# A change to a kernel

A Trainium2 kernel in raw Bass. Each change is traced through the code before it is run; then its result is given, and at the end why.

## The inputs

From the reference program:

~~~python
D_MODEL = 1024
BATCH = 1
SEQ = 1024
DEPTH = 1
CONV_WIDTH = 4
NORM_EPS = 1e-6
RWKV_HEADS = 4
D_A = D_MODEL // 4
RWKV_HEAD_DIM = D_A // RWKV_HEADS
RWKV_DECAY_LORA = 32
RWKV_AAA_LORA = 32
RWKV_GATE_LORA = 64
RWKV_GN_EPS = 64e-5
A_COLS = 3 * D_A + RWKV_DECAY_LORA + RWKV_AAA_LORA + RWKV_GATE_LORA
GDN_HEADS = 4
D_B = D_MODEL // 2
GDN_HEAD_DIM = D_B // GDN_HEADS
GDN_CHUNK = 64
B_COLS = 4 * D_B + 2 * GDN_HEADS
D_C = D_MODEL - D_A - D_B
LRU_BLOCKS = 4
LRU_BLOCK_DIM = D_C // LRU_BLOCKS
LRU_C = 8.0
C_COLS = 2 * D_C
D_MIX = D_A + D_B + D_C
N_IN = A_COLS + B_COLS + C_COLS
MOE_GROUPS = 4
MOE_EXPERTS_PER_GROUP = 8
MOE_EXPERTS = MOE_GROUPS * MOE_EXPERTS_PER_GROUP
MOE_TOP_K = 2
D_EXPERT = D_MODEL // 4
MOE_BLOCK = 128
kernel_name = 'hybrid_rwkv7_gdn_rglru_hmoe'
~~~

The reference program's inputs, by name, type and shape:

~~~text
x: float32 [1, 1024, 1024]
norm_mix: float32 [1, 1024]
norm_ffn: float32 [1, 1024]
norm_final: float32 [1024]
w_in: float32 [1, 1024, 3464]
w_out: float32 [1, 1024, 1024]
rwkv_mu: float32 [1, 896]
rwkv_w0: float32 [1, 256]
rwkv_w2: float32 [1, 32, 256]
rwkv_a0: float32 [1, 256]
rwkv_a2: float32 [1, 32, 256]
rwkv_g2: float32 [1, 64, 256]
rwkv_k_k: float32 [1, 256]
rwkv_k_a: float32 [1, 256]
rwkv_r_k: float32 [1, 4, 64]
rwkv_lnx_w: float32 [1, 256]
rwkv_lnx_b: float32 [1, 256]
gdn_conv_w: float32 [1, 4, 1536]
gdn_a_log: float32 [1, 4]
gdn_dt_bias: float32 [1, 4]
gdn_norm_w: float32 [1, 128]
lru_conv_w: float32 [1, 4, 256]
lru_conv_b: float32 [1, 256]
lru_w_a: float32 [1, 4, 64, 64]
lru_b_a: float32 [1, 256]
lru_w_x: float32 [1, 4, 64, 64]
lru_b_x: float32 [1, 256]
lru_lambda: float32 [1, 256]
moe_w_group: float32 [1, 1024, 4]
moe_b_group: float32 [1, 4]
moe_w_expert: float32 [1, 1024, 32]
moe_b_expert: float32 [1, 32]
moe_w_gate: float32 [1, 32, 1024, 256]
moe_w_up: float32 [1, 32, 1024, 256]
moe_w_down: float32 [1, 32, 256, 1024]
~~~

## The kernel

This version passes the check below. Parts that the changes do not touch are left out, as marked.

~~~python
from contextlib import ExitStack
import numpy as np
import concourse.bass as bass
from concourse import mybir
F32 = mybir.dt.float32
I32 = mybir.dt.int32
U32 = mybir.dt.uint32
ALU = mybir.AluOpType
ACT = mybir.ActivationFunctionType
AX = mybir.AxisListType.X
P = 128
T = 1024
D = 1024
NT = T // P
KT = D // P
HALF = 512
# ... lines 17 to 26 left out
NG = T // P
CR = 64
NCR = T // CR
E = 32
# ... lines 31 to 33 left out
NR = 4
# ... lines 35 to 45 left out
for _name, _cols in (("ident", P), ("ones", P), ("ones64", P), ("upper", P), ("below", P), ("low", P),
# ... lines 47 to 53 left out
def constants():
# ... lines 55 to 59 left out
    put("ident", i == j)
# ... lines 61 to 83 left out
LRU_AT = KT * 2 * DC
# ... lines 85 to 97 left out
class Build:
    def __init__(self, nc, ins, out, stop=None, dbg=None):
# ... lines 100 to 106 left out
        before = self.nc.snapshot_sems()
# ... lines 108 to 110 left out
    def con(self, name):
        a, n = CON[name]
        return self.cons[:, a:a + n]
# ... lines 114 to 125 left out
    def norm_stage(self):
        nc = self.nc
        with ExitStack() as c:
            x = self.sb(c, "x_in", [P, NT, D])
            sq = self.sb(c, "x_sq", [P, D])
            prow = self.sb(c, "par_rows_sb", [P, P])
            ss = self.sb(c, "x_ss", [P, NT])
            rs = self.sb(c, "x_rs", [P, NT])
# ... lines 134 to 149 left out
            def _(act):
                for half in range(2):
                    for i in range(4 * half, 4 * half + 4):
# ... lines 153 to 155 left out
                        act.activation(sq[:], x[:, i, :], ACT.Square, accum_out=ss[:, i:i + 1]).then_inc(s_ss, 1)
                    act.wait_ge(s_v, 2 * half + 2)
                    cols = slice(4 * half, 4 * half + 4)
                    act.activation(rs[:, cols], rs[:, cols], ACT.Sqrt).then_inc(s_rs, 1)
# ... lines 160 to 163 left out
            def _(dve):
                for half in range(2):
                    cols = slice(4 * half, 4 * half + 4)
                    dve.wait_ge(s_ss, 4 * half + 4)
                    dve.tensor_scalar(rs[:, cols], ss[:, cols], 1.0 / D, EPS, ALU.mult, ALU.add).then_inc(s_v, 1)
                    dve.wait_ge(s_v, 2 * half + 1)
                    dve.reciprocal(rs[:, cols], rs[:, cols]).then_inc(s_v, 1)
                    dve.wait_ge(s_rs, half + 1)
                    for i in range(4 * half, 4 * half + 4):
                        dve.tensor_scalar(x[:, i, :], x[:, i, :], rs[:, i:i + 1], None, ALU.mult).then_inc(s_xn, 1)
# ... lines 174 to 180 left out
            def _(pe):
                pe.wait_ge(s_par, 16)
                pe.wait_ge(s_con, 16)
                pe.transpose(self.bank[7][:, 0:NPAR], prow[0:NPAR, :], self.con("ident")[0:NPAR, 0:NPAR]).then_inc(s_par_t, 1)
                for t in range(2 * KT):
# ... lines 186 to 189 left out
                    for q in range(4):
                        ins = pe.transpose(self.bank[t % 6][:, q * P:(q + 1) * P],
                                           x[:, 4 * half + q, kt * P:(kt + 1) * P], self.con("ident"))
# ... lines 193 to 202 left out
    def lru_parts(self, c):
# ... lines 204 to 207 left out
        raw = self.arena[:, LRU_AT + 14 * T:LRU_AT + 14 * T + 2 * (3 + T)].rearrange("p (j t) -> p j t", j=2)
        v = self.sb(c, "lru_small", [P, 12, 2])
        S = {n: self.sem(c, "lru_" + n) for n in (
            "wz", "wg", "proj", "raw", "gelu", "conv", "gates", "sig", "spe", "spd", "act", "step", "init", "out")}
        def on_sync(sp):
            sp.wait_ge(S["wz"], 1)
            for g, name in enumerate(("lru_w_a", "lru_w_x")):
# ... lines 215 to 217 left out
        def on_pool(pool):
            pool.memset(wg[:], 0.0).then_inc(S["wz"], 1)
            pool.memset(raw[:, :, 0:3], 0.0).then_inc(S["init"], 1)
        def on_pe(pe):
            pe.wait_ge(self.w_lru_landed, 16 * KT)
            for m in range(4):
# ... lines 224 to 227 left out
                ins.then_inc(S["proj"], 1)
            pe.wait_ge(S["wg"], 16 * 8)
            pe.wait_ge(S["raw"], 4)
# ... lines 231 to 238 left out
        def on_act(act):
# ... lines 240 to 243 left out
            for m in range(2):
                act.wait_ge(S["proj"], m + 1)
                for half in range(2):
                    act.activation(raw[:, m, 3 + half * HALF:3 + (half + 1) * HALF], self.bank[2 * m + half][:],
                                   ACT.Copy).then_inc(S["raw"], 1)
            for m in range(2):
                act.wait_ge(S["proj"], m + 3)
# ... lines 251 to 269 left out
        def on_dve(dve):
# ... lines 271 to 294 left out
            dve.wait_ge(S["raw"], 4)
            dve.wait_ge(S["init"], 1)
            for j in range(2):
                taps = [self.parc("lru_conv", 4 * j + t) for t in range(4)]
                dve.tensor_scalar(xb[:, j, :], raw[:, j, 3:3 + T], taps[3], self.parc("lru_conv_b", j),
                                  ALU.mult, ALU.add).then_inc(S["conv"], 1)
                for t in (2, 1, 0):
                    dve.wait_ge(S["conv"], 4 * j + 3 - t)
                    dve.scalar_tensor_tensor(xb[:, j, :], raw[:, j, t:t + T], taps[t], xb[:, j, :],
# ... lines 304 to 318 left out
    def invert_pe(self, pe, W, S, lhs, upd, tur, ye, levels, final_turn, between=None):
        for lv in range(levels + (1 if final_turn else 0)):
            if lv == 1 and between:
                between()
            for g in range(2):
                W(pe, "i_upd", 2 * lv + g + 1)
                for q in range(4):
                    ins = pe.transpose(self.bank[g][:, q * P:(q + 1) * P], upd[:, 4 * g + q, :], self.con("ident"))
# ... lines 327 to 341 left out
    def invert_act(self, act, W, S, tur, ye, levels, final_turn, between=None):
# ... lines 343 to 362 left out
    def gdn_stage(self):
        nc = self.nc
        K = dict(w0=16, w1=16, w2=16, proj=3, raw=6, sil=3, sq=2, ss=4, ln=4, rs=2, qn=2, gcr=2, gr=8, ge=2, gm=4, trv=2, trk=2,
# ... lines 366 to 368 left out
        with ExitStack() as c:
            zw = self.sb(c, "gdn_work", [P, 18624])
            raw = self.sb(c, "gdn_raw", [P, 3, 3 + T])
# ... lines 372 to 395 left out
            sq = v3(r3, 2)
            upd, tur = (v3(r3[:, k * T:(k + 1) * T], NG) for k in range(2))
            qn, kn = (v3(carve(T), NG) for _ in range(2))
            kd, kbg, vb = (v3(carve(T), NG) for _ in range(3))
# ... lines 400 to 406 left out
            S = {n: self.sem(c, "gdn_" + n) for n in K}
# ... lines 408 to 411 left out
            def waits(h):
                return lambda eng, name, n: eng.wait_ge(S[name], h * K[name] + n)
            @block.sync
            def _(sp):
# ... lines 416 to 421 left out
                with sp.Fori(1, GH) as h:
                    for m in range(3):
                        waits(h - 1)(sp, "proj", m + 1)
# ... lines 425 to 427 left out
            def _(pool):
                low = self.con("low").unsqueeze(1).to_broadcast([P, 4, P])
                lows = self.con("low_strict").unsqueeze(1).to_broadcast([P, 4, P])
# ... lines 431 to 437 left out
            def _(pe):
# ... lines 439 to 456 left out
                pe.matmul(self.bank[6][:, 0:32], self.con("upper"), gl, start=True, stop=True)
                pe.matmul(self.bank[6][:, 32:64], self.con("ones"), gl, start=True, stop=True).then_inc(Z["pe"], 1)
                pe.wait_ge(Z["d"], 14)
                tiles = dict(raw=raw, sq=sq, qn=qn, kn=kn, cv=cv, glb=glb, am=am, nn=nn, upd=upd, tur=tur, ye=ye, vb=vb,
                             kd=kd, kbg=kbg, wt=wt, st=st, vn=vn, at=at, og=og, wqkv=wqkv)
                for m, b0 in enumerate((4, 6, 2)):
# ... lines 463 to 465 left out
                self.heads(pe, lambda h, last: self.gdn_pe(pe, waits(h), waits(h + 1), last, S, tiles))
            @block.scalar
            def _(act):
# ... lines 469 to 482 left out
                def raw_out(W, m):
                    W(act, "proj", m + 1)
                    for half in range(2):
                        act.activation(raw[:, m, 3 + half * HALF:3 + (half + 1) * HALF], self.bank[(4, 6, 2)[m] + half][:],
                                       ACT.Copy).then_inc(S["raw"], 1)
# ... lines 488 to 490 left out
                def body(h, last):
                    W, W1 = waits(h), waits(h + 1)
                    for m in range(2):
                        W(act, "sil", m + 1)
                        act.activation(sq[:, m, :], cv[:, m, :], ACT.Square).then_inc(S["sq"], 1)
                    for b in range(4):
                        W(act, "ss", b + 1)
                        act.activation(sq[:, b // 2, b % 2 * HALF:(b % 2 + 1) * HALF], self.bank[b][:], ACT.Ln, bias=EPS).then_inc(S["ln"], 1)
                    for m in range(2):
                        W(act, "ln", 2 * m + 2)
                        act.activation(sq[:, m, :], sq[:, m, :], ACT.Exp, scale=-0.5).then_inc(S["rs"], 1)
# ... lines 502 to 513 left out
                    if not last:
                        raw_out(W1, 0)
# ... lines 516 to 519 left out
                    if not last:
                        raw_out(W1, 1)
                        silu(W1, 0)
# ... lines 523 to 526 left out
                    if not last:
                        silu(W1, 1)
                        raw_out(W1, 2)
                for m in range(3):
                    raw_out(waits(0), m)
# ... lines 532 to 535 left out
            def _(dve):
# ... lines 537 to 552 left out
                zd(dve.tensor_tensor(sm[:, 5, :, :], sm[:, 4, :, :], scal[:, :, 0, :], ALU.subtract))
# ... lines 554 to 557 left out
                dve.memset(raw[:, :, 0:3], 0.0).then_inc(Z["pad"], 1)
                dve.wait_ge(Z["pad"], 1)
                tiles = dict(raw=raw, sq=sq, qn=qn, kn=kn, cv=cv, glb=glb, am=am, nn=nn, upd=upd, vb=vb, kd=kd, kbg=kbg,
# ... lines 561 to 565 left out
                self.heads(dve, lambda h, last: self.gdn_dve(dve, h, waits(h), waits(h + 1), last, S, tiles))
# ... lines 567 to 570 left out
    def gdn_project(self, pe, S, wqkv, m, b0, n):
        kt, half = n // 2, n % 2
        ins = pe.matmul(self.bank[b0 + half][:], wqkv[:, m, kt, :], self.hT[:, kt, half * HALF:(half + 1) * HALF],
                        start=kt == 0, stop=kt == KT - 1)
        if n == 2 * KT - 1:
            ins.then_inc(S["proj"], 1)
# ... lines 577 to 579 left out
    def gdn_conv(self, dve, W, S, t, m):
        cv, raw = t["cv"], t["raw"]
        W(dve, "raw", 2 * m + 2)
        dve.tensor_scalar(cv[:, m, :], raw[:, m, 3:3 + T], t["taps"][:, 4 * m + 3:4 * m + 4], None, ALU.mult).then_inc(S["conv"], 1)
        for k in (2, 1, 0):
            W(dve, "conv", 4 * m + 3 - k)
            dve.scalar_tensor_tensor(cv[:, m, :], raw[:, m, k:k + T], t["taps"][:, 4 * m + k:4 * m + k + 1], cv[:, m, :],
                                     ALU.mult, ALU.add).then_inc(S["conv"], 1)
    def gdn_pe(self, pe, W, W1, last, S, t):
        bank = self.bank
        ident = self.con("ident")
        col = lambda q: slice(q * P, (q + 1) * P)
        W(pe, "raw", 6)
        W(pe, "hs", 2)
        for g in range(2):
            for q in range(4):
                ins = pe.matmul(bank[4 + g][:, col(q)], t["glb"][:, 4 * g + q, :], self.con("upper"), start=True, stop=True)
            ins.then_inc(S["gcr"], 1)
        for b in range(4):
            W(pe, "sq", b // 2 + 1)
            pe.matmul(bank[b][:], self.con("ones"), t["sq"][:, b // 2, b % 2 * HALF:(b % 2 + 1) * HALF],
                      start=True, stop=True).then_inc(S["ss"], 1)
        W(pe, "qn", 2)
        for g in range(2):
            for q in range(4):
                ins = pe.transpose(bank[g][:, col(q)], t["kn"][:, 4 * g + q, :], ident)
            ins.then_inc(S["trk"], 1)
        for g in range(2):
            for q in range(4):
                k = t["kn"][:, 4 * g + q, :]
                ins = pe.matmul(bank[2 + g][:, col(q)], k, k, start=True, stop=True)
            ins.then_inc(S["kk"], 1)
        W(pe, "gr", 8)
        for g in range(2):
            for q in range(4):
                ins = pe.matmul(bank[4 + g][:, col(q)], t["qn"][:, 4 * g + q, :], t["kn"][:, 4 * g + q, :], start=True, stop=True)
            ins.then_inc(S["qk"], 1)
        W(pe, "sil", 3)
        for g in range(2):
            for q in range(4):
                ins = pe.transpose(bank[6 + g][:, col(q)], t["cv"][:, 2, (4 * g + q) * P:(4 * g + q + 1) * P], ident)
            ins.then_inc(S["trv"], 1)
        def scores_turn():
            W(pe, "kv", 6)
            for g in range(2):
                W(pe, "am", g + 1)
                for q in range(4):
                    ins = pe.transpose(bank[6 + g][:, col(q)], t["am"][:, 4 * g + q, :], ident)
# ... lines 628 to 630 left out
        for g in range(2):
            W(pe, "i_tur", 12 + g + 1)
            for q in range(4):
                ins = pe.matmul(bank[2 + g][:, col(q)], t["tur"][:, 4 * g + q, :], t["vb"][:, 4 * g + q, :], start=True, stop=True)
            ins.then_inc(S["u"], 1)
        for g in range(2):
            for q in range(4):
                ins = pe.matmul(bank[4 + g][:, col(q)], t["kbg"][:, 4 * g + q, :], t["tur"][:, 4 * g + q, :], start=True, stop=True)
# ... lines 639 to 641 left out
        if not last:
            W1(pe, "w0", 16)
        for i in range(NG):
            W(pe, "st", i + 1)
            pe.matmul(bank[6][:, 0:P], t["wt"][:, i, :], t["st"][:, i, :], start=True, stop=True).then_inc(S["ws"], 1)
            if not last:
# ... lines 648 to 650 left out
            if not last:
                self.gdn_project(pe, S, t["wqkv"], 0, 4, 2 * i + 1)
        for g in range(2):
            for q in range(4):
                ins = pe.matmul(bank[g][:, col(q)], t["qn"][:, 4 * g + q, :], t["st"][:, 4 * g + q, :], start=True, stop=True)
            ins.then_inc(S["qs"], 1)
            for q in range(4):
                ins = pe.matmul(bank[2 + g][:, col(q)], t["at"][:, 4 * g + q, :], t["vn"][:, 4 * g + q, :], start=True, stop=True)
            ins.then_inc(S["av"], 1)
        if not last:
            W(pe, "st", 9)
            W1(pe, "w1", 16)
# ... lines 663 to 665 left out
        for g in range(2):
            for q in range(4):
                ins = pe.transpose(bank[g][:, col(q)], t["og"][:, 4 * g + q, :], ident)
            ins.then_inc(S["ot"], 1)
        if not last:
            W1(pe, "w2", 16)
# ... lines 672 to 674 left out
    def gdn_dve(self, dve, h, W, W1, last, S, t):
        bank = self.bank
        four = lambda b: bank[b][:].rearrange("p (a b) -> p a b", a=4)
        grp = lambda a, g: a[:, 4 * g:4 * g + 4, :]
        hs, cv, raw = t["hs"], t["cv"], t["raw"]
# ... lines 680 to 684 left out
        for i in range(NG):
            W(dve, "gcr", i // 4 + 1)
            dve.tensor_scalar(t["e"][:, i, :], bank[4 + i // 4][:, i % 4 * P:(i % 4 + 1) * P], hs[:, 0, i:i + 1], 0.0,
                              ALU.subtract, ALU.max).then_inc(S["gr"], 1)
        flat8 = lambda a: a.rearrange("p a b -> p (a b)")
        for m, dst, scale in ((0, t["qn"], float(P) ** -0.5), (1, t["kn"], 1.0)):
            W(dve, "rs", m + 1)
            dve.scalar_tensor_tensor(flat8(dst), cv[:, m, :], scale, t["sq"][:, m, :], ALU.mult, ALU.mult).then_inc(S["qn"], 1)
# ... lines 693 to 697 left out
        dve.tensor_copy(t["upd"], self.con("ident").unsqueeze(1).to_broadcast([P, NG, P])).then_inc(S["i_init"], 1)
# ... lines 699 to 708 left out
        m0 = self.con("lev_low")[:, 0:P].bitcast(U32).unsqueeze(1).to_broadcast([P, 4, P])
# ... lines 710 to 713 left out
        for g in range(2):
            W(dve, "trv", g + 1)
            dve.tensor_tensor(grp(t["vb"], g), four(6 + g), wide(4, g), ALU.mult).then_inc(S["kv"], 1)
# ... lines 717 to 723 left out
        for i in range(NG):
            W(dve, "ws", i + 1)
            dve.tensor_tensor(t["vn"][:, i, :], t["u"][:, i, :], bank[6][:, 0:P], ALU.subtract).then_inc(S["vn"], 1)
# ... lines 727 to 739 left out
        dve.tensor_reduce(t["ssum"][:, 0, :], t["osq"], AX, ALU.add).then_inc(S["osq"], 1)
        W(dve, "osq", 2)
        dve.tensor_scalar(t["ssum"][:, 1, :], t["ssum"][:, 0, :], 1.0 / P, EPS, ALU.mult, ALU.add).then_inc(S["osq"], 1)
        if not last:
            self.gdn_taps(dve, h + 1, W1, S, t)
            self.gdn_conv(dve, W1, S, t, 0)
        W(dve, "ol", 2)
        dve.tensor_tensor(t["og"], t["osb"], t["ssum"][:, 2, :].unsqueeze(2).to_broadcast([P, NG, P]), ALU.mult).then_inc(S["og"], 1)
        W(dve, "og", 1)
        zh = t["zs"][:, bass.ds(h, 1), :, :].rearrange("p o i v -> p (o i) v")
        dve.tensor_tensor(t["og"], t["og"], zh, ALU.mult).then_inc(S["og"], 1)
        if not last:
            self.gdn_conv(dve, W1, S, t, 1)
# ... lines 753 to 759 stand in the diff
            f = lambda n, shape: self.sb(c, "rwkv_" + n, [P] + shape)
            used = [0]
            def g(*shape):
                n = int(np.prod(shape))
                a = self.arena[:, used[0]:used[0] + n]
                used[0] += n
                if len(shape) == 1:
                    return a
                names = "abc"[:len(shape)]
                return a.rearrange("p (%s) -> p %s" % (" ".join(names), " ".join(names)), **dict(zip(names, shape)))
            H = HALF
            NCH = H // CR
            w, lw, lot = f("w", [3, KT, P]), f("lora_w", [3, P]), f("lo", [T])
            raw, xs, pp, car = f("raw", [3, 1 + H]), g(3, H), f("par", [10]), f("carry", [3])
            sg, a, gs, rs, cs, ex, te = (g(H) for _ in range(7))
            pt, pin, pm, pe_ = (g(H) for _ in range(4))
            kk, k2, b, bon = (g(H) for _ in range(4))
            rm = f("reset", [H])
            kr = f("kap_r", [NCH, 2, P])
            ki, ni, vb, kh, nh = (g(NCH, P) for _ in range(5))
            vt, kht, nht = (g(NCH, P) for _ in range(3))
            ak, an = g(NCH, 2, P), g(NCH, 2, P)
            upd, tur, ye, us = f("upd", [NCH, P]), kh, nh, vb
# ... lines 783 to 785 left out
            lnx = f("lnx", [2])
            st = f("state", [NCH + 1, P])
            o, oc, osq = sg, ex, te
            S = {n: self.sem(c, "rwkv_" + n) for n in K}
# ... lines 790 to 793 left out
            col = lambda q: slice(q * P, (q + 1) * P)
            def waits(n):
                return lambda e, name, k: e.wait_ge(S[name], n * K[name] + k)
            def loops(eng, body):
                with eng.Fori(0, 3) as n:
                    body(n, n >> 1, n & 1, waits(n), waits(n + 1), False)
                body(3, 1, 1, waits(3), waits(4), True)
            lru_sync, lru_pool, lru_pe, lru_act, lru_dve = self.lru_parts(c)
            @block.sync
            def _(sp):
                lru_sync(sp)
                sp.dma_start(wlo[:], win[:, :, 3 * DA:3 * DA + P]).then_inc(Z["wl"], 16)
                sp.wait_ge(Z["lz"], 1)
                with sp.Fori(0, 2) as p:
                    for m in range(3):
# ... lines 809 to 815 stand in the diff
                lru_pool(pool)
                pool.memset(lw[:], 0.0).then_inc(Z["lz"], 1)
                pool.memset(lraw[:, 0:1], 0.0).then_inc(Z["init"], 1)
                pool.memset(rm[:], 1.0).then_inc(Z["init"], 1)
                pool.wait_ge(Z["init"], 2)
                pool.memset(rm[:].rearrange("p (c t) -> p c t", t=CR)[:, :, 0:1], 0.0).then_inc(Z["init"], 1)
                pool.memset(car[:], 0.0).then_inc(Z["init"], 1)
                pool.memset(st[:, NCH, :], 0.0).then_inc(Z["init"], 1)
            @block.tensor
            def _(pe):
                lru_pe(pe)
                pe.wait_ge(self.lru_sig, 8)
                pe.wait_ge(Z["wl"], 16)
                for kt in range(KT):
                    for half in range(2):
                        ins = pe.matmul(bank[6 + half][:], wlo[:, kt, :], self.hT[:, kt, half * H:(half + 1) * H],
                                        start=kt == 0, stop=kt == KT - 1)
                ins.then_inc(Z["lp"], 1)
                def project(n, k):
                    m, kt = k // KT, k % KT
# ... lines 836 to 841 stand in the diff
                pe.wait_ge(Z["w"], 96)
                for k in range(3 * KT):
                    project(0, k)
                pe.wait_ge(Z["lt"], 2)
                low_rank(0)
# ... lines 847 to 862 stand in the diff
                        W(pe, "bd", 2 * s + 12)
                        for g in range(4):
                            bk = (6, 7, 0, 1, 2, 3, 4, 5)[4 * s + g]
                            if bk < 6:
                                W(pe, "tokv", bk + 1) if bk < 2 else W(pe, "tok", bk - 1)
                            for q in range(2):
                                i = 2 * g + q
                                ins = pe.matmul(bank[bk][:, q * 256:(q + 1) * 256], src[:, i, :],
                                                kr[:, i, :, :].rearrange("p a b -> p (a b)"), start=True, stop=True)
                            ins.then_inc(S["sc"], 1)
                    W(pe, "am", 8)
                    self.invert_pe(pe, W, S, an[:, :, 0, :], upd, tur, ye, 5, False)
                    W(pe, "i_upd", 12)
                    W(pe, "m0", 1)
                    if not last:
                        pe.wait_ge(Z["w"], ((n + 1) >> 1) * 96 + 96)
                    for i in range(NCH):
# ... lines 880 to 883 left out
                        if not last:
                            project(n + 1, 2 * i)
                        W(pe, "rh", i + 1)
                        pe.matmul(bank[7][:, 0:P], upd[:, i, :], rhs[:, i % 2, :], start=True, stop=True).then_inc(S["c2"], 1)
                        pe.matmul(bank[0][:, 0:P], kht[:, i, :], vt[:, i, :], start=True, stop=False)
                        W(pe, "u", i + 1)
                        pe.matmul(bank[0][:, 0:P], nht[:, i, :], us[:, i, :], start=False, stop=True).then_inc(S["c3"], 1)
                        if not last:
                            project(n + 1, 2 * i + 1)
                    for g in range(2):
                        for q in range(4):
                            i = 4 * g + q
                            pe.matmul(bank[1 + g][:, col(q)], st[:, i, :], kr[:, i, 1, :], start=True, stop=False)
# ... lines 897 to 905 stand in the diff
                        W(pe, "st", 8)
# ... lines 907 to 912 stand in the diff
            def _(act):
                lru_act(act)
                act.wait_ge(self.lru_out, 1)
                act.wait_ge(Z["lp"], 1)
                for half in range(2):
                    act.activation(lraw[:, 1 + half * H:1 + (half + 1) * H], bank[6 + half][:], ACT.Copy).then_inc(Z["lr"], 1)
                act.wait_ge(Z["ld"], 2)
                act.activation(lot[0:32, :], lot[0:32, :], ACT.Tanh).then_inc(Z["lt"], 1)
                act.activation(lot[64:128, :], lot[64:128, :], ACT.Sigmoid).then_inc(Z["lt"], 1)
                def raw_out(W, m):
# ... lines 923 to 929 stand in the diff
                key_squares(waits(0))
                def body(n, p, hf, W, W1, last):
                    W(act, "pp", 1)
                    for m, dst in enumerate((sg, a)):
                        W(act, "lo", m + 1)
                        act.activation(dst[:], bank[m][:], ACT.Sigmoid, bias=pp[:, 3 + m:4 + m]).then_inc(S["sg"], 1)
                    W(act, "lo", 3)
                    act.activation(gs, bank[2][:], ACT.Copy).then_inc(S["sg"], 1)
                    W(act, "ss", 1)
                    act.activation(rs, bank[6][:], ACT.Ln, bias=EPS).then_inc(S["ln"], 1)
                    W(act, "ln", 1)
                    act.activation(rs, rs, ACT.Exp, scale=-0.5).then_inc(S["rs"], 1)
                    W(act, "ex", 2)
                    act.activation(pt, cs, ACT.Exp, scale=-EM05).then_inc(S["px"], 1)
                    act.activation(pin, cs, ACT.Exp, scale=EM05).then_inc(S["px"], 1)
                    act.activation(pm, ex, ACT.Exp, scale=-EM05).then_inc(S["px"], 1)
                    act.activation(pe_, te, ACT.Exp, scale=-EM05).then_inc(S["px"], 1)
                    for s, dst in ((1, kht), (2, nht)):
                        for g in range(2):
                            W(act, "tr", 2 * s + g + 1)
                            act.activation(dst[:, 4 * g:4 * g + 4, :].rearrange("p a b -> p (a b)"), bank[2 * s + g][:],
                                           ACT.Copy).then_inc(S["tok"], 1)
                    self.invert_act(act, W, S, tur, ye, 5, False)
                    for i in range(NCH):
                        W(act, "c1", i + 1)
                        act.activation(rhs[:, i % 2, :], bank[6][:, 0:P], ACT.Copy).then_inc(S["rh"], 1)
# ... lines 956 to 962 stand in the diff
                    W(act, "vl", 1)
# ... lines 964 to 969 stand in the diff
            def _(dve):
                lru_dve(dve)
                dve.wait_ge(Z["init"], 5)
                dve.wait_ge(Z["lr"], 2)
                dve.tensor_tensor(lot[:], lraw[:, 0:T], lraw[:, 1:1 + T], ALU.subtract).then_inc(Z["ld"], 1)
                dve.wait_ge(Z["ld"], 1)
                dve.scalar_tensor_tensor(lot[:], lot[:], self.parc("mu_lo"), lraw[:, 1:1 + T], ALU.mult, ALU.add).then_inc(Z["ld"], 1)
                dve.wait_ge(Z["lt"], 2)
                ch = lambda x: x.rearrange("p (c t) -> p c t", t=CR)
# ... lines 979 to 1006 stand in the diff
                    dve.tensor_tensor(ex, cs, sg, ALU.subtract).then_inc(S["ex"], 1)
                    c3 = cs.rearrange("p (c t) -> p c t", t=CR)
                    dve.tensor_tensor(te.rearrange("p (c t) -> p c t", t=CR), c3[:, :, CR - 1:CR].to_broadcast([P, NCH, CR]),
                                      c3, ALU.subtract).then_inc(S["ex"], 1)
                    W(dve, "kp", 2)
                    dve.scalar_tensor_tensor(k2, k2, 1.0, xs[:, 1, :], ALU.add, ALU.mult).then_inc(S["kp"], 1)
                    W(dve, "kp", 3)
                    dve.scalar_tensor_tensor(b, xs[:, 0, :], pp[:, 7:8], k2, ALU.mult, ALU.mult).then_inc(S["rk"], 1)
                    W(dve, "rs", 1)
                    dve.tensor_tensor(kk, kk, rs, ALU.mult).then_inc(S["kp"], 1)
                    W(dve, "bs", 1)
                    dve.tensor_tensor(bon, bank[7][:], xs[:, 2, :], ALU.mult).then_inc(S["bon"], 1)
                    W(dve, "kp", 4)
                    dve.tensor_tensor(b, kk, a, ALU.mult).then_inc(S["kp"], 1)
                    W(dve, "kp", 5)
                    W(dve, "px", 4)
                    plus, minus = self.con("half"), self.con("nhalf")
                    for dst, src, sign, dec in ((kh, k2, plus, pe_), (nh, b, minus, pe_), (kr[:, :, 0, :], kk, plus, pm),
                                                (kr[:, :, 1, :], xs[:, 0, :], plus, pt), (ki, k2, plus, pin), (ni, b, minus, pin)):
                        for g in range(2):
                            dve.scalar_tensor_tensor(dst[:, :, g * CR:(g + 1) * CR], ch(src), sign[:, g:g + 1], ch(dec[:]),
                                                     ALU.mult, ALU.mult).then_inc(S["bd"], 1)
                    dve.tensor_copy(upd[:], self.con("ident").unsqueeze(1).to_broadcast([P, NCH, P])).then_inc(S["i_init"], 1)
                    for g in range(2):
                        W(dve, "tr", g + 1)
# ... lines 1032 to 1034 left out
                    for s, dst in enumerate((ak, an)):
# ... lines 1036 to 1042 left out
                    m0 = self.con("lev_up")[:, 0:P].bitcast(U32).unsqueeze(1).to_broadcast([P, 4, P])
# ... lines 1044 to 1061 left out
                    W(dve, "lnx", 1)
                    if not last:
                        shift(n + 1, W1)
                    W(dve, "vr", 1)
                    dve.scalar_tensor_tensor(oc, oc, lnx[:, 0:1], cs, ALU.mult, ALU.mult).then_inc(S["y"], 1)
                    W(dve, "y", 1)
                    dve.scalar_tensor_tensor(oc, oc, lnx[:, 1:2], bon, ALU.add, ALU.add).then_inc(S["y"], 1)
                    W(dve, "y", 2)
                    dve.tensor_tensor(self.mixT[:, bass.ds(p, 1), bass.ds(hf * H, H)], oc.unsqueeze(1), gs.unsqueeze(1),
                                      ALU.mult).then_inc(S["mx"], 1)
                loops(dve, body)
    def route_stage(self):
        nc = self.nc
        with ExitStack() as c:
# ... lines 1076 to 1080 left out
            sq = f("sq", [D])
# ... lines 1082 to 1084 left out
            ss, rs = f("ss", [NT]), f("rs", [NT])
            lg = f("logits", [NT, 36])
            S = {n: self.sem(c, "rt_" + n) for n in (
                "x", "small", "prod", "x2", "ss", "ms", "rc", "rt", "h2", "turn", "turned", "log", "lg",
                "step", "ex", "cum", "oh", "slot", "gd", "vd")}
# ... lines 1090 to 1101 left out
            tmp = sq[:, 4 * P:4 * P + NT * 2 * E].rearrange("p (i k e) -> p i k e", k=2, e=E)
# ... lines 1103 to 1110 left out
            rr = sq[:, 0:4 * P].rearrange("p (n s) -> p n s", n=4)
# ... lines 1112 to 1140 left out
            def _(pe):
                def turn(i):
                    pe.wait_ge(S["h2"], i + 1)
                    if i:
                        pe.wait_ge(S["turned"], 2 * i)
                    for kt in range(KT):
                        ins = pe.transpose(bank[4 + kt // 4][:, kt % 4 * P:(kt % 4 + 1) * P], h2[:, i % 2, kt * P:(kt + 1) * P],
                                           self.con("ident"))
                        if kt % 4 == 3:
                            ins.then_inc(S["turn"], 1)
# ... lines 1151 to 1158 left out
                for i in range(NT + 3):
# ... lines 1160 to 1169 left out
                    if 2 <= i < NT + 2:
                        turn(i - 2)
# ... lines 1172 to 1175 left out
                pe.matmul(bank[0][:, 0:NT * E], self.con("below"), o, start=True, stop=True)
                pe.matmul(bank[1][:, 0:NT * E], self.con("ones"), o, start=True, stop=True).then_inc(S["cum"], 1)
# ... lines 1178 to 1181 left out
            def _(act):
                for i in range(NT + 1):
                    if i < NT:
                        act.wait_ge(S["x2"], 2 * i + 2)
                        if i:
                            act.wait_ge(S["ss"], i)
                        act.activation(sq[:], x2[:, i, :], ACT.Square, accum_out=ss[:, i:i + 1]).then_inc(S["ss"], 1)
                        act.wait_ge(S["rc"], i + 1)
                        act.activation(rs[:, i:i + 1], rs[:, i:i + 1], ACT.Sqrt).then_inc(S["rt"], 1)
                    if i >= 1:
                        for b in range(2):
                            act.wait_ge(S["turn"], 2 * (i - 1) + b + 1)
# ... lines 1194 to 1198 left out
                act.activation(g4[:, 3, :, :], g4[:, 3, :, :], ACT.Exp).then_inc(S["ex"], 1)
                act.wait_ge(S["vd"], 1)
                act.activation(sm[:, 6, :], sm[:, 5, :], ACT.Exp).then_inc(S["ex"], 1)
            @block.vector
            def _(dve):
# ... lines 1204 to 1208 left out
                for i in range(NT):
                    dve.wait_ge(S["prod"], i + 1)
                    for half in range(2):
                        xs = x2[:, i, half * HALF:(half + 1) * HALF]
                        dve.tensor_tensor(xs, bank[2 * (i % 2) + half][:], xs, ALU.add).then_inc(S["x2"], 1)
                    dve.wait_ge(S["ss"], i + 1)
                    dve.tensor_scalar(rs[:, i:i + 1], ss[:, i:i + 1], 1.0 / D, EPS, ALU.mult, ALU.add).then_inc(S["ms"], 1)
                    dve.wait_ge(S["ms"], i + 1)
                    dve.reciprocal(rs[:, i:i + 1], rs[:, i:i + 1]).then_inc(S["rc"], 1)
                    dve.wait_ge(S["rt"], i + 1)
                    if i >= 2:
                        dve.wait_ge(S["turn"], 2 * (i - 2) + 2)
                        dve.wait_ge(ST[i % 2], 16 * (i // 2))
                    dve.scalar_tensor_tensor(h2[:, i % 2, :], x2[:, i, :], rs[:, i:i + 1], gain[:], ALU.mult, ALU.mult).then_inc(S["h2"], 1)
# ... lines 1223 to 1231 left out
                dve.tensor_tensor(g4[:, 3, :, :], grp, b4(sm[:, 0, :]), ALU.subtract).then_inc(S["gd"], 1)
                step(dve.tensor_tensor(g4[:, 0, :, :], grp, b4(sm[:, 0, :]), ALU.is_equal))
                step(dve.tensor_tensor(g4[:, 1, :, :], g4[:, 0, :, :], self.con("idx4").unsqueeze(1).to_broadcast([P, NT, 4]), ALU.mult))
# ... lines 1235 to 1243 left out
                dve.tensor_tensor(sm[:, 5, :], top[:, :, 1], top[:, :, 0], ALU.subtract).then_inc(S["vd"], 1)
# ... lines 1245 to 1249 left out
                step(dve.tensor_tensor(oh[:].rearrange("p i k e -> p (i k) e"), self.con("iota_e").unsqueeze(1).to_broadcast([P, 2 * NT, E]),
                                       eid[:].rearrange("p i k -> p (i k)").unsqueeze(2).to_broadcast([P, 2 * NT, E]), ALU.is_equal))
                dve.tensor_tensor(ohs[:], oh[:, :, 0, :], oh[:, :, 1, :], ALU.add).then_inc(S["oh"], 1)
                dve.wait_ge(S["ex"], 2)
# ... lines 1254 to 1264 left out
                step(dve.tensor_tensor(cmp7[:], cnt.unsqueeze(2).to_broadcast([P, E, 7]), self.con("j128").unsqueeze(1).to_broadcast([P, E, 7]),
                                       ALU.is_gt))
                step(dve.tensor_reduce(ov[:, 0, :], cmp7[:], AX, ALU.add))
                step(dve.tensor_tensor_scan(ov[:, 1, :], self.con("ones")[:, 0:E], ov[:, 0, :], 0.0, ALU.mult, ALU.add))
                step(dve.tensor_tensor(ov[:, 2, :], ov[:, 1, :], ov[:, 0, :], ALU.subtract))
                step(dve.tensor_scalar(ov[:, 3, :], ov[:, 2, :], float(P), float(P * (E - 1)), ALU.mult, ALU.add))
                step(dve.tensor_tensor(ov[:, 3, :], ov[:, 3, :], self.con("iota_e128"), ALU.subtract))
# ... lines 1272 to 1274 left out
                step(dve.tensor_tensor(rank[:], rank[:], self.con("iota_e128").unsqueeze(1).to_broadcast([P, NT, E]), ALU.add))
# ... lines 1276 to 1282 left out
                for k in range(2):
                    step(dve.tensor_scalar(val[:].rearrange("p (i k) -> p i k", k=2)[:, :, k], self.con("iota_tok"), 2.0, 1.0 + k, ALU.mult, ALU.add))
                for n in range(2 * NT):
                    if n >= 4:
                        dve.wait_ge(S["cum"], n - 2)
                    dve.tensor_scalar(rr[:, n % 4, :], self.con("iota128"), slotf[:, n:n + 1], None, ALU.is_equal).then_inc(S["slot"], 1)
                    dve.tensor_scalar(bt[:, n % 4, :], self.con("iota_blk"), blkf[:, n:n + 1], val[:, n:n + 1], ALU.is_equal,
                                      ALU.mult).then_inc(S["slot"], 1)
                step(dve.tensor_tensor(cmpb[:], ov[:, 1, :].unsqueeze(1).to_broadcast([P, NOV, E]),
                                       self.con("iota_blk")[:, 0:NOV].unsqueeze(2).to_broadcast([P, NOV, E]), ALU.is_le))
# ... lines 1293 to 1304 left out
    def expert_stage(self):
        nc = self.nc
        with ExitStack() as c:
# ... lines 1308 to 1317 left out
            names = ("turn", "ta", "tv", "gu", "si", "hid", "ht", "htc", "dn", "ya", "yv", "ix", "init")
            S = {n: self.sem(c, "ex_" + n) for n in names}
            WL = self.w_landed
            GA = [self.sem(c, f"ex_gathered{j}") for j in range(NR)]
# ... lines 1322 to 1328 left out
                pool.indirect_dma_start(xg[b], None, self.h2d, bass.IndirectOffsetOnAxis(ap=ifrom[:, b:b + 1], axis=0),
                                        bounds_check=T - 1, oob_is_err=False).then_inc(sem, 16)
            def scatter(pool, b, sem):
                pool.indirect_dma_start(self.yd, bass.IndirectOffsetOnAxis(ap=ito[:, b:b + 1], axis=0), yo[:, b, :], None,
                                        bounds_check=2 * T - 1, oob_is_err=False).then_inc(sem, 16)
            def turns(eng, body):
                body(0)
                with eng.Fori(1, E // NR - 1) as it:
                    body(it)
                body(E // NR - 1)
            def further(eng, body):
                n = eng.value_load(self.extra[0:1, NOV:NOV + 1], min_val=0, max_val=NOV)
                with eng.If(n > 0):
                    with eng.Fori(0, NOV) as b:
# ... lines 1343 to 1348 stand in the diff
                    for j in range(NR):
                        sp.wait_ge(S["dn"], (it - 1) * (2 * NR) + 2 * j + 2)
                        self.load_expert(sp, it * NR + j, W[j], WL[j])
                def body(b):
                    e = sp.value_load(self.extra[0:1, bass.ds(b, 1)], min_val=0, max_val=E - 1)
                    self.load_expert(sp, e, W[0], V["w"])
                    sp.wait_ge(V["dn"], b * 2 + 2)
                    self.pass_gate(sp)
                sp.wait_ge(S["dn"], 2 * E)
                further(sp, body)
            @block.gpsimd
            def _(pool):
                def fetch(e, j, n):
# ... lines 1362 to 1364 left out
                    gather(pool, j, GA[j])
# ... lines 1366 to 1370 left out
                def body(it):
                    last = isinstance(it, int) and it == E // NR - 1
                    for j in range(NR):
                        e, b = it * NR + j, j % 2
                        n = NR + 2 * e + 1
                        if last:
                            n = NR + 2 * NR * it + j
                        else:
                            pool.wait_ge(S["turn"], (e + 1) * 2)
                            pool.wait_ge(GA[j], 16 * (it + 1))
# ... lines 1381 to 1407 left out
                pool.wait_ge(S["turn"], 2 * E)
                further(pool, over)
            def pe_turn(pe, b, sem):
                for kt in range(KT):
                    ins = pe.transpose(bank[4 + kt // 4][:, kt % 4 * P:(kt % 4 + 1) * P], xg[b].rearrange("t (p kt) -> t kt p", kt=KT)[:, kt, :], self.con("ident"))
# ... lines 1413 to 1418 left out
            def pe_hid(pe, sem):
                for q in range(2):
                    ins = pe.transpose(bank[6][:, q * P:(q + 1) * P], hid[:].rearrange("t (p q) -> t q p", q=2)[:, q, :], self.con("ident"))
# ... lines 1422 to 1428 left out
            def _(pe):
                pe.wait_ge(GA[0], 16)
                pe_turn(pe, 0, S["turn"])
# ... lines 1432 to 1435 left out
                pe.wait_ge(GA[1], 16)
                pe_turn(pe, 1, S["turn"])
                def body(it):
                    for j in range(NR):
# ... lines 1440 to 1447 left out
                        if exists(e + 2):
                            pe.wait_ge(GA[(j + 2) % NR], 16 * (it + 1 + (j + 2) // NR))
                            pe_turn(pe, (j + 2) % NR, S["turn"])
# ... lines 1451 to 1458 left out
                def over(b):
                    pe.wait_ge(V["ga"], 16 * b + 16)
                    pe_turn(pe, 0, V["turn"])
# ... lines 1462 to 1473 left out
            def act_turned(act, b, q, n, SS):
                act.wait_ge(SS["turn"], n)
# ... lines 1476 to 1500 left out
            def dve_turned(dve, b, n, SS):
                dve.wait_ge(SS["turn"], n)
# ... lines 1503 to 1532 left out
    def final_stage(self):
        nc = self.nc
        with ExitStack() as c:
            y = self.sb(c, "fin_y", [P, NT, 2, D])
            gain = self.sb(c, "fin_gain", [P, D])
            sq = self.sb(c, "fin_sq", [P, D])
            ss = self.sb(c, "fin_ss", [P, NT])
            x2 = self.x2
            S = {n: self.sem(c, "fin_" + n) for n in ("g", "a", "b", "ss", "ms", "rc", "rt", "o", "out")}
# ... lines 1542 to 1555 left out
            def _(act):
                for i in range(NT):
                    act.wait_ge(S["b"], i + 1)
                    if i:
                        act.wait_ge(S["ss"], i)
                    act.activation(sq[:], x2[:, i, :], ACT.Square, accum_out=ss[:, i:i + 1]).then_inc(S["ss"], 1)
                    act.wait_ge(S["rc"], i + 1)
                    act.activation(ss[:, i:i + 1], ss[:, i:i + 1], ACT.Sqrt).then_inc(S["rt"], 1)
            @block.vector
            def _(dve):
# ... lines 1566 to 1572 left out
                for i in range(NT):
                    dve.wait_ge(S["ss"], i + 1)
                    dve.tensor_scalar(ss[:, i:i + 1], ss[:, i:i + 1], 1.0 / D, EPS, ALU.mult, ALU.add).then_inc(S["ms"], 1)
                    dve.wait_ge(S["ms"], i + 1)
                    dve.reciprocal(ss[:, i:i + 1], ss[:, i:i + 1]).then_inc(S["rc"], 1)
# ... lines 1578 to 1580 left out
                    dve.scalar_tensor_tensor(x2[:, i, :], x2[:, i, :], ss[:, i:i + 1], gain[:], ALU.mult, ALU.mult).then_inc(S["o"], 1)
    def build(self):
        nc = self.nc
        with self.ctx as c:
# ... lines 1585 to 1614 left out
            with ExitStack() as m:
# ... lines 1616 to 1619 left out
                if self.stop == "mix":
# ... lines 1621 to 1652 left out
    ins = {k: nc.dram_tensor(k, a.shape, _mybir.dt.from_np(a.dtype), kind="ExternalInput").ap() for k, a in arrays.items()}
# ... lines 1654 to 1657 left out
~~~

## The check

Each version is built for the chip and then run in the instruction-level simulator with its race detector on. The run must end, and the outputs must be finite and agree with the reference within bounds. A version can fail by a data race, a semaphore race, a deadlock, NaN or inf, wrong values, a read of memory that it has not written, or a refusal by the build. The simulator fills memory that was never written with NaN and refuses most reads of bytes that still belong to an earlier tile.

## Change 1, to the kernel above

~~~diff
--- before.py
+++ after.py
@@ -753,7 +753,7 @@
         W(dve, "mx", 2)
     def rwkv_stage(self):
         nc = self.nc
-        K = dict(lnx=1, proj=3, raw=3, lo=3, sg=3, pp=1, car=2, xs=4, sq=1, ss=1, ln=1, rs=1, cs=1, ex=2, px=4, kp=5, rk=1, bs=1,
+        K = dict(lnx=1, proj=3, raw=3, lo=3, sg=3, pp=1, car=2, xs=5, sq=1, ss=1, ln=1, rs=1, cs=1, ex=2, px=4, kp=5, rk=1, bs=1,
                  bon=1, bd=14, tr=6, tok=4, tokv=2, sc=8, am=8, i_init=1, i_turn=10, i_tur=10, i_y=10, i_ye=10, i_w=10, i_upd=12,
                  m0=1, c1=8, rh=8, c2=8, u=8, c3=8, st=8, ot=2, o=2, m1=1, oc=1, osq=1, m2=1, vl=1, vr=1, y=2, mx=1)
         with ExitStack() as c:
@@ -809,7 +809,7 @@
                         sp.dma_start(w[:, m, :, :], win[:, :, bass.ds(p * P + m * DA, P)]).then_inc(Z["w"], 16)
                     for m, (name, r0, r1) in enumerate((("rwkv_w2", 0, 32), ("rwkv_a2", 32, 64), ("rwkv_g2", 64, 128))):
                         sp.dma_start(lw[r0:r1, m, :], self.i[name][:, bass.ds(p * P, P)]).then_inc(Z["w"], 16)
-                    sp.wait_ge(S["lo"], p * 6 + 6)
+                    sp.wait_ge(S["proj"], p * 6 + 6)
                     self.pass_gate(sp)
             @block.gpsimd
             def _(pool):
@@ -836,6 +836,12 @@
                     ins = pe.matmul(bank[3 + m][:], w[:, m, kt, :], self.hT[:, kt, bass.ds((n & 1) * H, H)], start=kt == 0, stop=kt == KT - 1)
                     if kt == KT - 1:
                         ins.then_inc(S["proj"], 1)
+                def turn(k, src, W):
+                    W(pe, "bd", 2 * k + 2)
+                    for g in range(2):
+                        for q in range(4):
+                            ins = pe.transpose(bank[2 * k + g][:, col(q)], src[:, 4 * g + q, :], self.con("ident"))
+                        ins.then_inc(S["tr"], 1)
                 def low_rank(n):
                     for m in range(3):
                         pe.matmul(bank[m][:], lw[:, m, :], lot[:, bass.ds((n & 1) * H, H)], start=True, stop=True).then_inc(S["lo"], 1)
@@ -847,16 +853,13 @@
                 def body(n, p, hf, W, W1, last):
                     W(pe, "sq", 1)
                     pe.matmul(bank[6][:], self.con("ones64"), rs, start=True, stop=True).then_inc(S["ss"], 1)
+                    W(pe, "sg", 3)
+                    turn(0, vb, W)
                     W(pe, "rk", 1)
                     pe.matmul(bank[7][:], self.con("ones64"), b, start=True, stop=True).then_inc(S["bs"], 1)
                     W(pe, "raw", 3)
-                    W(pe, "sg", 3)
-                    for s, src in enumerate((vb, kh, nh)):
-                        W(pe, "bd", 2 * s + 2)
-                        for g in range(2):
-                            for q in range(4):
-                                ins = pe.transpose(bank[2 * s + g][:, col(q)], src[:, 4 * g + q, :], self.con("ident"))
-                            ins.then_inc(S["tr"], 1)
+                    turn(1, kh, W)
+                    turn(2, nh, W)
                     W(pe, "bon", 1)
                     W(pe, "ln", 1)
                     for s, src in enumerate((ki, ni)):
@@ -897,9 +900,6 @@
                             pe.matmul(bank[1 + g][:, col(q)], vt[:, i, :], ak[:, i, 1, :], start=False, stop=False)
                             ins = pe.matmul(bank[1 + g][:, col(q)], us[:, i, :], an[:, i, 1, :], start=False, stop=True)
                         ins.then_inc(S["ot"], 1)
-                    if not last:
-                        for k in range(2 * KT, 3 * KT):
-                            project(n + 1, k)
                     W(pe, "o", 2)
                     pe.matmul(bank[6][:], self.con("ones64"), o, start=True, stop=True).then_inc(S["m1"], 1)
                     if not last:
@@ -907,6 +907,9 @@
                         low_rank(n + 1)
                     W(pe, "osq", 1)
                     pe.matmul(bank[7][:], self.con("ones64"), osq, start=True, stop=True).then_inc(S["m2"], 1)
+                    if not last:
+                        for k in range(2 * KT, 3 * KT):
+                            project(n + 1, k)
                     W(pe, "mx", 1)
                 loops(pe, body)
             @block.scalar
@@ -923,7 +926,7 @@
                     W(act, "proj", m + 1)
                     act.activation(raw[:, m, 1:1 + H], bank[3 + m][:], ACT.Copy).then_inc(S["raw"], 1)
                 def key_squares(W):
-                    W(act, "xs", 4)
+                    W(act, "xs", 3)
                     act.activation(rs, xs[:, 1, :], ACT.Square, scale=pp[:, 5:6]).then_inc(S["sq"], 1)
                 for m in range(3):
                     raw_out(waits(0), m)
@@ -956,7 +959,7 @@
                         W(act, "c2", i + 1)
                         act.activation(us[:, i, :], bank[7][:, 0:P], ACT.Copy).then_inc(S["u"], 1)
                     if not last:
-                        for m in range(3):
+                        for m in range(2):
                             raw_out(W1, m)
                     W(act, "m2", 1)
                     act.activation(cs, bank[7][:], ACT.Ln, scale=1.0 / CR, bias=GN_EPS).then_inc(S["vl"], 1)
@@ -964,6 +967,7 @@
                     act.activation(cs, cs, ACT.Exp, scale=-0.5).then_inc(S["vr"], 1)
                     if not last:
                         key_squares(W1)
+                        raw_out(W1, 2)
                     W(act, "mx", 1)
                 loops(act, body)
             @block.vector
@@ -979,28 +983,35 @@
                 def shift(n, W):
                     dve.tensor_copy(pp[:], self.par[:, bass.ds((n >> 1) * 10 + PAR["rwkv"], 10)]).then_inc(S["pp"], 1)
                     dve.tensor_tensor(raw[:, :, 0], car[:], keep(n).to_broadcast([P, 3]), ALU.mult).then_inc(S["car"], 1)
-                    W(dve, "raw", 3)
+                    W(dve, "raw", 2)
                     W(dve, "car", 1)
                     W(dve, "pp", 1)
-                    dve.tensor_tensor(xs, raw[:, :, 0:H], raw[:, :, 1:1 + H], ALU.subtract).then_inc(S["xs"], 1)
+                    dve.tensor_tensor(xs[:, 0:2, :], raw[:, 0:2, 0:H], raw[:, 0:2, 1:1 + H], ALU.subtract).then_inc(S["xs"], 1)
+                    W(dve, "xs", 1)
+                    for m in range(2):
+                        mix(m)
+                def shift_v(W):
+                    W(dve, "raw", 3)
+                    dve.tensor_tensor(xs[:, 2, :], raw[:, 2, 0:H], raw[:, 2, 1:1 + H], ALU.subtract).then_inc(S["xs"], 1)
                     dve.tensor_copy(car[:], raw[:, :, H]).then_inc(S["car"], 1)
-                    W(dve, "xs", 1)
-                    for m in range(3):
-                        dve.scalar_tensor_tensor(xs[:, m, :], xs[:, m, :], pp[:, m:m + 1], raw[:, m, 1:1 + H],
-                                                 ALU.mult, ALU.add).then_inc(S["xs"], 1)
+                    W(dve, "xs", 4)
+                    mix(2)
+                def mix(m):
+                    dve.scalar_tensor_tensor(xs[:, m, :], xs[:, m, :], pp[:, m:m + 1], raw[:, m, 1:1 + H],
+                                             ALU.mult, ALU.add).then_inc(S["xs"], 1)
                 def keep(n):
                     return self.cons[:, bass.ds((n & 1) + CON["keep"][0], 1)]
                 shift(0, waits(0))
                 def body(n, p, hf, W, W1, last):
                     dve.tensor_copy(lnx[:], pp[:, 8:10]).then_inc(S["lnx"], 1)
                     dve.tensor_tensor(st[:, 0, :], st[:, NCH, :], keep(n).to_broadcast([P, P]), ALU.mult).then_inc(S["m0"], 1)
+                    shift_v(W)
+                    W(dve, "xs", 5)
                     for g in range(2):
-                        W(dve, "xs", 4)
                         dve.tensor_scalar(vb[:, :, g * CR:(g + 1) * CR], ch(xs[:, 2, :]), self.con("half")[:, g:g + 1], None,
                                           ALU.mult).then_inc(S["bd"], 1)
                     W(dve, "sg", 2)
                     dve.tensor_tensor_scan(cs, rm[:], sg, 0.0, ALU.mult, ALU.add).then_inc(S["cs"], 1)
-                    W(dve, "xs", 4)
                     dve.tensor_scalar(k2, a, -1.0, pp[:, 6:7], ALU.add, ALU.mult).then_inc(S["kp"], 1)
                     dve.tensor_scalar(kk, xs[:, 1, :], pp[:, 5:6], None, ALU.mult).then_inc(S["kp"], 1)
                     W(dve, "cs", 1)
@@ -1343,6 +1354,8 @@
                         body(b)
             @block.sync
             def _(sp):
+                for j in range(2):
+                    sp.wait_ge(GA[j], 16)
                 for j in range(NEARLY, NR):
                     self.load_expert(sp, j, W[j], WL[j])
                 with sp.Fori(1, E // NR) as it:
~~~

### Trace

1. Hunks in order.
   - `K`: `xs` goes from 4 to 5.
   - `sync`: the weight reload waits on `S["proj"]` at `p*6+6`, not `S["lo"]`. It touches `w`, `lw`.
   - New PE helper `turn(k, src, W)`: banks 2k and 2k+1, semaphores `bd`, `tr`.
   - PE body: `W(pe,"sg",3)` and the `vb` transposes move ahead of `rk`/`bs`. The `kh` and `nh` transposes stay after `raw` 3.
   - PE: `project(n+1,k)` for k=16..23 (bank 5) moves from after `ot` to after `m2`.
   - ACT: `key_squares` waits `xs` 3. `raw_out(W1,2)` moves after `key_squares(W1)`.
   - DVE: `shift` handles m=0,1. The new `shift_v` handles m=2 and the `car` copy. `mix` is factored out. The waits before `vb` become one `xs` 5, and the one before `k2` goes.
   - Expert `sync`: waits on `GA[0]` and `GA[1]` at 16 before loading experts NEARLY..3.

2. Count of `xs`. `shift` increments once for the subtract and twice in `mix(0)`, `mix(1)`, which gives 3. `shift_v` adds its subtract (4) and `mix(2)` (5). Five per pass matches `xs=5`. For pass 0 the values are 1..5, for pass 1 they are 6..10, and for pass 3 they are 16..20. `waits(n)` gives n*5+k, so `W(dve,"xs",4)` in pass 3 is 19, the `shift_v` subtract. Every increment is on the Vector queue, so no two engines can meet one of these waits.

3. Are the other counts still whole? `car` has one increment in `shift` and one in `shift_v`, so 2, in the same order. `raw` stays 3 per pass: the prologue gives 1..3, and body n gives (n+1)*3+1, +2, later +3. `proj` is 3 per pass: 3 in the prologue and 3 in each of bodies 0, 1, 2, ending at 12. `tr` gets 2 per `turn`, 6 in all, in the order vb, kh, nh as before. `bd` waits 2, 4 and 6 match the production order vb, kh, nh.

4. Weight reload. Does `proj` at `p*6+6` cover the readers of both `w` and `lw`? For p=0 it is 6, the last matmul of `project(1, 23)`, in body 0. That instruction comes after `low_rank(n + 1)` in the PE program. The Trainium skill's TensorE page says MATMULs start and complete in program order, so `low_rank(1)` has finished reading `lw` by then. All `project(1,·)` reads of `w` are done too. For p=1 it is 12, reached in body 2. In body 1 PE waits `Z["w"]` at `((1+1)>>1)*96+96` = 192 before `project(2,0)`, and the six DMAs of p=1 supply it. With the old `lo` wait the moved projection would have been exposed. The new wait closes that.

5. PE banks. `turn(0)` writes banks 0 and 1. Their latest contents are `low_rank(n)`, read by ACT for `sg` increments 1 and 2; `W(pe,"sg",3)` stands directly before it. `turn(1)` writes 2 and 3, `turn(2)` writes 4 and 5: bank 2 is freed by `sg` 3, and banks 3..5 by `W(pe,"raw",3)`, still ahead of both. `bs` into bank 7 follows the previous body's `W(pe,"mx",1)`; `mx` follows `vr`, which follows ACT's read of bank 7 for `vl`. No ordering is lost by moving `sg` 3 forward.

6. Moved projection into bank 5. Its old place was earlier than the new one, so every evacuation that preceded it still does. Its new neighbours use bank 7 (`m2`) and banks 0..2 (`low_rank`). ACT reads bank 5 only after `proj` 3, and the next writer of bank 5 is `turn(2)`, after `raw` 3. `start=kt == 0` opens the group and no other open group shares the bank.

7. ACT's write of `raw[:,2,1:1+H]`: is pass n's data still being read? Readers are the `shift_v(n)` subtract, the `car` copy and `mix(2)`. `key_squares(W1)` just before waits `xs` (n+1)*5+3, which lies beyond n*5+5, the `mix(2)` of pass n. The `car` copy precedes that `mix(2)` on the strictly FIFO Vector queue. For `raw[:,0..1]`, the `car` copy reads column H of all three rows; ACT has earlier waited `ex` 2 of pass n, issued after `shift_v(n)`, whose `xs` 5 is itself waited. Both overwrites come after the reads.

8. Vector carry. `shift(n+1)` reads `car[:]` to form `raw[:,:,0]`; `shift_v(n)` wrote it early in body n, with `W(dve,"xs",5)` on the later `mix(2)` in between, so the value is landed and belongs to pass n. `raw[:,2,0]`, written by `shift(n+1)`, is read by `shift_v(n+1)` after `W(dve,"car",1)`. ACT's later write starts at column 1, so it leaves column 0 alone. For n=0, `car` is zeroed by Pool and covered by `Z["init"]` 5.

9. Mixing operands. `mix(2)` uses `pp[:,2:3]`, loaded by `shift(n)` for the same pass, and the next overwrite of `pp` is in `shift(n+1)`. `kk` reads `xs[:,1,:]`, done at `xs` 3, and `vb` reads `xs[:,2,:]`; both stand after the `xs` 5 wait. `bon` and `kr` come later. `key_squares` reads `xs[:,1,:]`, written by `mix(1)`, which makes `xs` 3. The removed wait before `k2` has no uncovered reader. Names resolve: `mix` is defined before `shift(0)` is called. The new slices are SBUF operands starting at partition 0.

10. Can the new chain stall? Body 0: PE issues `m2` after `osq`, then the m=2 projection, needing no further wait. ACT passes `m2`, then `key_squares(W1)` needs `shift(1)`, which needs only `raw` 3+2 = 5, already issued by ACT. Then `raw_out(W1,2)` needs `proj` 6, which PE gives before its `mx` wait. DVE reaches `mx` without `raw` 6. Body 1 starts with `shift_v` on `raw` 6: supplied. PE needs `sq`, then `sg` 3, which ACT gives from `lo` and `pp` alone; `bd` 2 comes before `rk` on DVE. Body 3 waits `raw` 12, given in body 2, and skips `shift`. There is no cycle.

11. Expert `sync`. `gather(pool, j, GA[j])` adds 16. PE already waits `GA[0]` and `GA[1]` at 16. The printed Sync block performs only weight loads and these waits, so the gathers could depend on it only through `WL` for experts NEARLY..3; the first lines of `fetch` and its opening calls are left out. Can a second gather meet the wait at 16? In `body(0)` Pool itself does `pool.wait_ge(GA[j], 16 * (it + 1))` before reusing the slot, so only the first gather supplies the first 16, and later counts only exceed it. This wait orders no data; it delays the loads.

12. Weighing. Nothing printed fails. The riskiest access is the reload of `lw` and `w` under the changed semaphore, closed by `project(n + 1, k)` following `low_rank(n + 1)` on PE. Next is the late `raw_out(W1, 2)`, closed by the `xs` 3 wait in `key_squares(W1)`. The remaining doubt is the unseen Pool opening in the expert stage. The forecast is that the version passes.

Verdict before the run: it passes the check (chance of passing: 88 in 100).

### Result

The version passed the check.

## Why change 1 passed

A near version failed with a data race:

~~~text
RaceCondition: Single-core race (core 0)
WRITE(rwkv_w) without proper synchronization with prior op READ(rwkv_w) which is PE instruction #428, but this WRITE is only synchronized with PE instructions through #426. The current op is SDMA packets on HWDGE queue of SP (qSPDynamicHW) engines 0,1,2,3,4,5,6,7,8,9,10,11,12,13,14,15 (#35 on engine 0).
Prior Instruction I-945 :  PE Matmult out=[dt.float32@bank5_set:[[512, 128], [1, 512]]] in=[dt.float32@hT_or_x2_set:R[PE_tmp_776][[8192, 128], [1, 512]], dt.float32@rwkv_w_set+2048:[[3072, 128], [1, 128]]] start_tensor_calc=True stop_tensor_calc=False tile_size=(128, 128) tile_position=(0, 0) 
[cut]
~~~

From that version to this one:

~~~diff
--- before.py
+++ after.py
@@ -810,5 +810,5 @@
                     for m, (name, r0, r1) in enumerate((("rwkv_w2", 0, 32), ("rwkv_a2", 32, 64), ("rwkv_g2", 64, 128))):
                         sp.dma_start(lw[r0:r1, m, :], self.i[name][:, bass.ds(p * P, P)]).then_inc(Z["w"], 16)
-                    sp.wait_ge(S["lo"], p * 6 + 6)
+                    sp.wait_ge(S["proj"], p * 6 + 6)
                     self.pass_gate(sp)
             @block.gpsimd
~~~

The place that could most easily break is the weight reload. `project(n + 1, k)` for the m=2 slice now stands after `low_rank(n + 1)` and the `m2` matmul, so `S["lo"]` no longer marks the last read of `w`.

`lo` rises by 3 per pass: in body 0 `low_rank(1)` brings it to 6, exactly `p * 6 + 6` for p=0. In the near version the Sync engine could then start the p=1 loads while `project(1, 16)` to `project(1, 23)` were still to come. Its message fits: the prior read goes to bank 5, which is `bank[3 + m]` with m=2, and reads `rwkv_w` at offset 2048 = 2·8·128, the start of that slice. It is PE #428, while the write is ordered only through #426, likely the third matmul of `low_rank(1)`.

In the kernel before the change the same `lo` wait was enough because those projections came before `low_rank`. Here `sp.wait_ge(S["proj"], p * 6 + 6)` is met by `project(1, 23)` (3 from the prologue, 3 from body 0). The Trainium skill's TensorE page says MATMULs start and complete in program order, so that also covers `low_rank(1)`'s reads of `lw`. The deciding rule, that the wait must cover the last reader, comes from the code and the message.

On a chip. No chip run of this version is shown, and a pass in the simulator leaves that open.

The trace in hindsight. The forecast was right. Step 4 decided it: it counted `proj` to 6 and 12, covered `lw` by TensorE order, and said the old `lo` wait "would have been exposed", which the near run confirms.

Step 11 is false where it says "The printed Sync block performs only weight loads and these waits": the block also waits on `S["dn"]` and `V["dn"]`, does `sp.value_load`, and calls `self.pass_gate(sp)`. Step 11 draws its next clause from that sentence with "so"; the clause still holds for the first gathers, because the waits and value loads signal nothing and `self.pass_gate(sp)` is called only in the body given to `further`, after `S["dn"]` has reached `2 * E`. The same step rested partly on left-out opening lines of `fetch`; the pass settles, for the simulator, that the added `GA` waits do not hang.

To carry over. When the last matmuls that read a weight buffer move past another group on the same engine, check that the wait guarding the buffer's reload still covers the new last reader, for example by counting its increment or a later matmul's.
